# A change to a kernel

A Trainium2 kernel in raw Bass for eight cores. Each change is traced through the code before it is run; then its result is given, and at the end why.

## The inputs

From the reference program:

~~~python
D_MODEL = 1024
BATCH = 8
SEQ = 4096
DEPTH = 1
CTX_LEN = 256
GRID_W = 64
D_RNN = 1024
N_LRU_BLOCKS = 16
LRU_BLOCK = D_RNN // N_LRU_BLOCKS
CONV_W = 4
LRU_C = 8.0
N_HEADS = 16
HEAD_DIM = 64
D_NA = N_HEADS * HEAD_DIM
WIN_R = 8
WIN_C = 16
QBLK_C = 16
KBLK_C = 32
ROPE_BASE = 10000.0
N_EXPERTS = 16
D_EXPERT = 2048
EC_CAPACITY = 2
IN_SIZES = (D_RNN, D_RNN, D_NA, D_NA, D_NA, D_MODEL, D_MODEL)
N_IN = sum(IN_SIZES)
EPS = 1e-6
NEG_INF = -1e30
def setup_inputs(seed: int = 0) -> dict:
    key = jax.random.key(seed)
    ks = jax.random.split(key, 24)
    f32 = jnp.float32
    def nrm(k, shape, fan_in):
        return jax.random.normal(k, shape, f32) * (fan_in ** -0.5)
    def small(k, shape):
        return 0.02 * jax.random.normal(k, shape, f32)
    u = jax.random.uniform(ks[14], (DEPTH, 2, D_RNN), f32, minval=0.9, maxval=0.999)
    p = u ** (1.0 / LRU_C)
    lam = jnp.log(p) - jnp.log1p(-p)
    return {
        'x': jax.random.normal(ks[0], (BATCH, SEQ, D_MODEL), f32),
        'c': jax.random.normal(ks[1], (BATCH, D_MODEL), f32),
        'ctx': jax.random.normal(ks[2], (BATCH, CTX_LEN, D_MODEL), f32),
        'c_ctx': jax.random.normal(ks[3], (D_MODEL,), f32),
        'w_mod': nrm(ks[4], (DEPTH, D_MODEL, 6 * D_MODEL), D_MODEL),
        'b_mod': small(ks[5], (DEPTH, 6 * D_MODEL)),
        'w_in': nrm(ks[6], (DEPTH, D_MODEL, N_IN), D_MODEL),
        'b_in': small(ks[7], (DEPTH, N_IN)),
        'conv_w': nrm(ks[8], (DEPTH, CONV_W, D_RNN), CONV_W),
        'conv_b': small(ks[9], (DEPTH, D_RNN)),
        'lru_wa': nrm(ks[10], (DEPTH, 2, N_LRU_BLOCKS, LRU_BLOCK, LRU_BLOCK), LRU_BLOCK),
        'lru_ba': small(ks[11], (DEPTH, 2, D_RNN)),
        'lru_wi': nrm(ks[12], (DEPTH, 2, N_LRU_BLOCKS, LRU_BLOCK, LRU_BLOCK), LRU_BLOCK),
        'lru_bi': small(ks[13], (DEPTH, 2, D_RNN)),
        'lru_lambda': lam,
        'na_rpb': 0.1 * jax.random.normal(ks[15], (DEPTH, N_HEADS, 2 * WIN_R - 1, 2 * WIN_C - 1), f32),
        'w_proj_rnn': nrm(ks[16], (DEPTH, D_RNN, D_MODEL), D_RNN),
        'w_proj_na': nrm(ks[17], (DEPTH, D_NA, D_MODEL), D_NA),
        'w_out': nrm(ks[18], (DEPTH, D_MODEL, D_MODEL), D_MODEL),
        'w_router': nrm(ks[19], (DEPTH, D_MODEL, N_EXPERTS), D_MODEL),
        'w_exp_gate': nrm(ks[20], (DEPTH, N_EXPERTS, D_MODEL, D_EXPERT), D_MODEL),
        'w_exp_up': nrm(ks[21], (DEPTH, N_EXPERTS, D_MODEL, D_EXPERT), D_MODEL),
        'w_exp_down': nrm(ks[22], (DEPTH, N_EXPERTS, D_EXPERT, D_MODEL), D_EXPERT),
        'final_norm': 1.0 + small(ks[23], (D_MODEL,)),
    }
~~~

## The kernel

This version passes the check below. Parts that the changes do not touch are left out, as marked.

~~~python
import numpy as np
from contextlib import ExitStack
import concourse.bass as bass
import concourse.mybir as mybir
from concourse.bass_utils import run_bass_kernel_spmd
import ml_dtypes
F32 = mybir.dt.float32
BF16 = mybir.dt.bfloat16
I32 = mybir.dt.int32
U16 = mybir.dt.uint16
AF = mybir.ActivationFunctionType
ALU = mybir.AluOpType
D = 1024
NLAT = 4096
# ... lines 15 to 26 left out
    def sb(self, name, n, dtype=F32):
        size = {F32: 4, I32: 4, BF16: 2, U16: 2}[dtype]
        self.off = (self.off + 31) // 32 * 32
        t = self.nc.alloc_sbuf_tensor_at(name, [128, n], dtype, offset=self.off)
        self.off += n * size
        assert self.off <= SB_HI, (name, self.off)
        return t[:, :]
# ... lines 34 to 37 left out
    def wait_ge(self, sem, value):
        if value > self.seen.get(id(sem), 0):
            self.e.wait_ge(sem, value)
            self.seen[id(sem)] = value
def spans(n0, n1, step=512):
    return [(t, min(t + step, n1)) for t in range(n0, n1, step)]
def build_nc():
    nc = bass.Bass("TRN2", target_bir_lowering=False)
    def din(name, shape, dt=F32):
        return nc.dram_tensor(name, list(shape), dt, kind="ExternalInput").ap()
    def dscratch(name, shape, dt):
        return nc.dram_tensor(name, list(shape), dt, kind="Internal").ap()
# ... lines 50 to 83 left out
    out_d = nc.dram_tensor("out", [NLAT, D], F32, kind="ExternalOutput").ap()
# ... lines 85 to 87 left out
    xn2_d = dscratch("xn2_s", [NLAT, D], BF16)
# ... lines 89 to 93 left out
    with es:
# ... lines 95 to 99 left out
        banks = [psum[:, 512 * i:512 * (i + 1)] for i in range(8)]
# ... lines 101 to 106 left out
        mem = Map(nc)
        identf = mem.sb("identf", 128)
        identb = mem.sb("identb", 128, BF16)
        mp = mem.sb("mp", 32)
        epsc = mem.sb("epsc", 2)
# ... lines 112 to 148 left out
        def sp_prep(e, w):
            e.dma_start(out=identf, in_=identf_d).then_inc(c_ident, 16)
# ... lines 151 to 209 left out
        def act_prep(e, w):
            w.wait_ge(s_cpp, 16)
            e.activation(out=s2, in_=cpp, func=AF.Silu).then_inc(a_s2, 1)
            def stat(ti):
                w.wait_ge(s_xin[ti % 4], 16 * (ti // 4 + 1))
                e.activation(out=junk1, in_=xin[ti % 4], func=AF.Square, accum_out=ss[:, ti:ti + 1]).then_inc(a_ss, 1)
                w.wait_ge(a_ss, ti + 1)
                w.wait_ge(c_eps, 2)
                e.activation(out=rstd[:, ti:ti + 1], in_=ss[:, ti:ti + 1], func=AF.Sqrt,
                             bias=epsc[:, 0:1], scale=1.0 / D).then_inc(a_rs, 1)
            stat(0)
            stat(1)
            for ti in range(34):
                if ti + 2 < 34:
                    stat(ti + 2)
                s_ = 1 if ti < 2 else 0
                w.wait_ge(d_mp, 2)
                for k in (0, 1, 2, 3):
                    hb = 0
                    w.wait_ge(p_tr, 2 * ti + hb + 1)
                    e.activation(out=xnTv[:, k, ti * 128:(ti + 1) * 128], in_=banks[2 * (ti % 3) + hb][:, (k % 4) * 128:(k % 4 + 1) * 128],
                                 func=AF.Identity, bias=mpv[:, s_, k:k + 1], scale=mpv[:, s_, 8 + k:9 + k]).then_inc(a_ev, 1)
            for n in BC_ACT:
                w.wait_ge(p_bc, n + 1)
                e.activation(out=modb[:, n * 512:(n + 1) * 512], in_=banks[6 + n % 2][:, :], func=AF.Identity).then_inc(a_bc, 1)
        def dve_prep(e, w):
            e.memset(epsc[:, 0:1], EPS).then_inc(c_eps, 1)
            e.memset(epsc[:, 1:2], 1.0).then_inc(c_eps, 1)
            def norm(ti):
                w.wait_ge(a_rs, ti + 1)
                e.reciprocal(out=rstd[:, ti:ti + 1], in_=rstd[:, ti:ti + 1]).then_inc(d_rc, 1)
                w.wait_ge(d_rc, ti + 1)
                w.wait_ge(p_tr, 2 * (ti - 3))
                e.tensor_scalar(out=xnf[ti % 4], in0=xin[ti % 4], scalar1=rstd[:, ti:ti + 1], scalar2=None,
                                op0=ALU.mult).then_inc(d_xnf, 1)
# ... lines 245 to 249 left out
            for s_ in range(2):
                e.tensor_tensor(out=mpv[:, s_, :], in0=b6v[:, :, s_], in1=bmpp[:, 0:16], op=ALU.add).then_inc(d_rc, 1)
                w.wait_ge(d_rc, 3 + s_)
                e.tensor_scalar(out=mpv[:, s_, 8:16], in0=mpv[:, s_, 8:16], scalar1=1.0, scalar2=None, op0=ALU.add).then_inc(d_mp, 1)
            w.wait_ge(d_mp, 2)
            for ti in range(34):
                if ti + 2 < 34:
                    t2 = ti + 2
                    w.wait_ge(a_rs, t2 + 1)
                    e.reciprocal(out=rstd[:, t2:t2 + 1], in_=rstd[:, t2:t2 + 1]).then_inc(d_rc, 1)
                    w.wait_ge(d_rc, t2 + 3)
                    w.wait_ge(p_tr, 2 * (t2 - 3))
                    e.tensor_scalar(out=xnf[t2 % 4], in0=xin[t2 % 4], scalar1=rstd[:, t2:t2 + 1], scalar2=None,
                                    op0=ALU.mult).then_inc(d_xnf, 1)
                s_ = 1 if ti < 2 else 0
                for k in (4, 5, 6, 7):
                    hb = 1
                    w.wait_ge(p_tr, 2 * ti + hb + 1)
                    e.tensor_scalar(out=xnTv[:, k, ti * 128:(ti + 1) * 128], in0=banks[2 * (ti % 3) + hb][:, (k % 4) * 128:(k % 4 + 1) * 128],
                                    scalar1=mpv[:, s_, 8 + k:9 + k], scalar2=mpv[:, s_, k:k + 1],
                                    op0=ALU.mult, op1=ALU.add).then_inc(d_ev, 1)
                if ti in MOD_AT:
# ... lines 272 to 274 left out
                    e.tensor_tensor(out=modrow[0:2, o:o + 512], in0=banks[7][0:2, :], in1=bmrow[0:2, o:o + 512], op=ALU.add).then_inc(d_mod, 1)
            for n in (4, 5):
                w.wait_ge(p_bc, n + 1)
                e.tensor_scalar(out=modb[:, n * 512:(n + 1) * 512], in0=banks[6 + n % 2][:, :], scalar1=1.0, scalar2=None,
                                op0=ALU.add).then_inc(d_bc, 1)
        mem.off = m_xnT
# ... lines 281 to 340 left out
        def pool_lru(e, w):
            def load(j):
# ... lines 343 to 347 left out
                e.dma_start(out=wlv[:, :, 128:256], in_=win_v[:, :, D + j * 128:D + (j + 1) * 128]).then_inc(s_wl[j % 2], 16)
# ... lines 349 to 354 left out
            for j in range(8):
# ... lines 356 to 358 left out
                e.tensor_tensor(out=IB[1][:, NCTX:TE], in0=IB[0][:, NCTX:TE], in1=IB[1][:, NCTX:TE], op=ALU.add).then_inc(q_h, 1)
# ... lines 360 to 390 left out
        def act_lru(e, w):
            w.wait_ge(s_lc, 80)
            e.activation(out=cneg, in_=lam, func=AF.Exp, scale=-1.0).then_inc(a_lc, 1)
            w.wait_ge(a_lc, 1)
            e.activation(out=cneg, in_=cneg, func=AF.Ln, bias=epsc[:, 1:2], scale=1.0).then_inc(a_lc, 1)
            def in_proj(j):
                w.wait_ge(d_conv, j)
                for t, (t0, t1) in enumerate(ETILES):
                    g = LT["x", j, t]
                    w.wait_ge(p_lt, g + 1)
                    e.activation(out=XIN[:, t0:t1], in_=banks[g % 4][:, 0:t1 - t0], func=AF.Identity,
                                 bias=binl[:, 8 + j:9 + j], scale=1.0).then_inc(a_lt, 1)
                w.wait_ge(d_yb, j - 1)
                for t, (t0, t1) in enumerate(LTILES):
                    g = LT["g", j, t]
                    w.wait_ge(p_lt, g + 1)
                    e.activation(out=GY[j % 2][:, t0 - NCTX:t1 - NCTX], in_=banks[g % 4][:, 0:t1 - t0],
                                 func=AF.Gelu_apprx_tanh, bias=binl[:, j:j + 1], scale=1.0).then_inc(a_lt, 1)
            def gates(j, d_, a_):
# ... lines 410 to 416 left out
                for t, (t0, t1) in enumerate(ETILES):
                    g = LT["z", j, d_, a_, t]
                    w.wait_ge(p_lt, g + 1)
                    e.activation(out=dst[:, t0:t1], in_=banks[g % 4][:, 0:t1 - t0], func=AF.Sigmoid,
                                 bias=lbv[:, d_, a_, j:j + 1], scale=1.0).then_inc(a_lt, 1)
            def exps(j, d_):
# ... lines 423 to 426 left out
                e.activation(out=AA, in_=XR, func=AF.Exp, scale=cnv[:, d_, j:j + 1]).then_inc(a_ex, 1)
                w.wait_ge(a_ex, n + 1)
                e.activation(out=XR, in_=XR, func=AF.Exp, scale=cn2v[:, d_, j:j + 1]).then_inc(a_ex, 1)
                w.wait_ge(a_ex, n + 2)
                e.activation(out=XR, in_=XR, func=AF.Sqrt, bias=epsc[:, 1:2], scale=-1.0).then_inc(a_ex, 1)
            def xcb(j):
# ... lines 433 to 435 left out
                e.activation(out=XCB, in_=XC, func=AF.Identity).then_inc(a_xcb, 1)
# ... lines 437 to 450 left out
        def dve_lru(e, w):
            w.wait_ge(a_lc, 2)
            e.tensor_scalar(out=cneg2, in0=cneg, scalar1=-16.0, scalar2=None, op0=ALU.mult).then_inc(d_lc, 1)
            w.wait_ge(d_lc, 1)
            e.tensor_scalar(out=cneg, in0=cneg, scalar1=-8.0, scalar2=None, op0=ALU.mult).then_inc(d_lc, 1)
            steps = [0]
            def conv(j):
# ... lines 458 to 460 left out
                e.tensor_scalar(out=XC, in0=XIN, scalar1=cwv[:, j, 2:3], scalar2=cb[:, j:j + 1],
                                op0=ALU.mult, op1=ALU.add).then_inc(d_cv, 1)
# ... lines 463 to 478 left out
            def ixc(j):
                for d_ in range(2):
                    w.wait_ge(a_lt, LT["z", j, d_, 1, 8] + 1)
                    w.wait_ge(d_conv, j + 1)
                    e.tensor_tensor(out=IB[d_], in0=IB[d_], in1=XC, op=ALU.mult).then_inc(d_ix, 1)
            def scan(j, d_):
# ... lines 485 to 488 left out
                e.tensor_tensor(out=Ib, in0=Ib, in1=XR, op=ALU.mult).then_inc(d_ir, 1)
                w.wait_ge(d_ir, n + 1)
                if d_ == 0:
                    e.tensor_tensor_scan(out=Ib, data0=AA, data1=Ib, initial=0.0, op0=ALU.mult, op1=ALU.add).then_inc(d_sc, 1)
                else:
                    e.tensor_tensor_scan(out=Ib[:, 0:NCTX][:, ::-1], data0=AA[:, 0:NCTX][:, ::-1], data1=Ib[:, 0:NCTX][:, ::-1],
                                         initial=0.0, op0=ALU.mult, op1=ALU.add).then_inc(d_cv, 1)
                    steps[0] += 1
                    w.wait_ge(d_cv, steps[0])
                    e.tensor_tensor_scan(out=Ib[:, NCTX:TE][:, ::-1], data0=AA[:, NCTX:TE][:, ::-1],
                                         data1=Ib[:, NCTX:TE][:, ::-1], initial=Ib[:, 0:1],
                                         op0=ALU.mult, op1=ALU.add).then_inc(d_sc, 1)
            conv(0)
            for j in range(8):
# ... lines 503 to 510 left out
                e.tensor_tensor(out=YB, in0=IB[1][:, NCTX:TE], in1=GY[j % 2], op=ALU.mult).then_inc(d_yb, 1)
        mem.off = m_xnT
# ... lines 513 to 535 left out
        mem.off = m_vt + 4128
        WV = mem.sb("WV", 8 * 1024, BF16)
        assert mem.off <= m_vt + NVQ * 4128
        mem.off = m_eb
        bvb = mem.sb("bvb", 1024)
        mem.off = m_yn
# ... lines 542 to 606 left out
        for G in range(NU + 8):
            if rot_at(G) is not None:
                MISC.append(("r", rot_at(G)))
            if ytr_at(G) is not None:
# ... lines 611 to 624 left out
        def qk_tile(X):
            hp, i = divmod(X, 17)
            if i == 0:
                return hp, 1, 0, NCTX
            c, which = divmod(i - 1, 2)
            return hp, which, NCTX + 512 * c, NCTX + 512 * (c + 1)
        def sp_na(e, w):
# ... lines 632 to 646 left out
            def load_v(q):
                hp, cb = divmod(q, 4)
# ... lines 649 to 661 left out
            def store_v(j):
                half, ti = divmod(j, 34)
# ... lines 664 to 700 left out
        def pool_na(e, w):
            def load_wq(hp):
                wv_ = wq[hp % 2].rearrange("p (k n) -> p k n", k=8)
                w.wait_ge(p_qk, 17 * (hp - 1))
                for i_, base in enumerate((2 * D, 3 * D)):
# ... lines 706 to 708 left out
            e.dma_start(out=WVv, in_=win_v[:, :, 4 * D:5 * D]).then_inc(s_wv, 16)
            for i in range(4):
                e.memset(VS[i], 1.0).then_inc(q_one, 1)
            def cos(n):
# ... lines 713 to 716 left out
                e.tensor_tensor(out=T1[n % 2], in0=QF[n % 2], in1=CS[k % 3][:, 0:512], op=ALU.mult).then_inc(q_t1, 1)
            def add(n):
                hp, i = divmod(n, 16)
                c, which = divmod(i, 2)
# ... lines 721 to 723 left out
                if which == 0:
                    e.tensor_tensor(out=QR[hp % 2][:, 512 * c:512 * (c + 1)], in0=T1[n % 2], in1=T2[n % 2], op=ALU.add).then_inc(q_rope, 1)
                else:
# ... lines 727 to 729 left out
                    for cb in range(4):
                        k0 = kcol0(cb)
                        ins = e.tensor_tensor(out=kv[:, cb, :, :], in0=t1[:, :, k0:k0 + 32], in1=t2[:, :, k0:k0 + 32], op=ALU.add)
                    ins.then_inc(q_rope, 1)
            for n in range(16):
                cos(n)
                if n:
                    add(n - 1)
            add(15)
# ... lines 739 to 742 left out
            for G in range(NU):
                if G % 48 == 0 and 0 < G // 48 < 7:
                    load_wq(G // 48 + 1)
                if rot_at(G) is not None:
                    cos(rot_at(G))
                if rot_done_at(G) is not None:
                    add(rot_done_at(G))
        def pe_na(e, w):
# ... lines 751 to 765 left out
            def v_proj(j):
                half, ti = divmod(j, 34)
# ... lines 768 to 845 left out
            for G in range(NU + 8):
                if G + 1 < NU:
                    scores(G + 1)
                if G < NU and half_at(G) is not None:
                    qk_half(*half_at(G))
                if rot_at(G) is not None:
# ... lines 852 to 854 left out
                if ytr_at(G) is not None:
                    y_tr(ytr_at(G))
        def act_na(e, w):
            w.wait_ge(s_nc, 32)
            def evac(X):
# ... lines 860 to 862 left out
                if X % 17 == 0:
                    w.wait_ge(p_s, 48 * (hp - 1))
                    e.activation(out=KC[hp % 2], in_=banks[5 + X % 2][:, 0:NCTX], func=AF.Identity,
                                 bias=binn[:, bcol:bcol + 1], scale=1.0).then_inc(a_qk, 1)
                else:
# ... lines 868 to 870 left out
                    e.activation(out=QF[n % 2], in_=banks[5 + X % 2], func=AF.Identity,
                                 bias=binn[:, bcol:bcol + 1], scale=1.0).then_inc(a_qk, 1)
            def bias(i):
                hp, m = divmod(i, 6)
# ... lines 875 to 877 left out
            def es(G):
# ... lines 879 to 881 left out
                if kind == "c":
                    C = 4 * q + i
                    w.wait_ge(p_pv, 2 * C - 2)
                    e.activation(out=EC[C % 2].rearrange("p (h c) -> p h c", h=2), in_=sv, func=AF.Exp, scale=0.125).then_inc(a_es, 1)
                else:
# ... lines 887 to 890 left out
                    e.activation(out=EB[L % 4].rearrange("p (h c) -> p h c", h=2)[:, :, 64 + c0:64 + c1], in_=sv[:, :, c0:c1],
                                 func=AF.Exp, scale=0.125).then_inc(a_es, 1)
            for X in range(17):
                evac(X)
                if X % 3 == 2:
                    bias(X // 3)
            bias(5)
            for G in range(NU):
                es(G)
                if evac_at(G) is not None:
                    evac(evac_at(G))
                hp, u = divmod(G, 48)
                if u % 8 == 1 and hp < 7:
                    bias(6 * hp + 6 + u // 8)
        def dve_na(e, w):
            def sin(n):
# ... lines 907 to 910 left out
                e.tensor_tensor(out=T2[n % 2], in0=banks[7], in1=CS[k % 3][:, 512:1024], op=ALU.mult).then_inc(d_t2, 1)
            def v_evac(j):
# ... lines 913 to 920 left out
                e.tensor_tensor(out=vsv[:, :, 0:64], in0=pvv[:, :, 0, :], in1=bvv[:, :, 0, :], op=ALU.add)
                e.tensor_tensor(out=vsv[:, :, 65:129], in0=pvv[:, :, 1, :], in1=bvv[:, :, 1, :], op=ALU.add).then_inc(d_vp, 1)
            def bias_mult(L):
                q, T = divmod(L, 8)
# ... lines 925 to 929 left out
                if T == 0:
                    e.tensor_tensor(out=ebv[:, :, 128:256], in0=ebv[:, :, 128:256], in1=tab[:, :, 0, 64:192], op=ALU.mult)
                    e.tensor_tensor(out=ebv[:, :, 256:448], in0=ebv[:, :, 256:448], in1=tab[:, :, 1, :], op=ALU.mult).then_inc(d_eb, 1)
                elif T == 7:
                    e.tensor_tensor(out=ebv[:, :, 64:256], in0=ebv[:, :, 64:256], in1=tab[:, :, 2, :], op=ALU.mult)
                    e.tensor_tensor(out=ebv[:, :, 256:384], in0=ebv[:, :, 256:384], in1=tab[:, :, 0, 0:128], op=ALU.mult).then_inc(d_eb, 1)
                else:
                    eb4 = ebv[:, :, 64:448].rearrange("p h (g c) -> p h g c", g=2)
                    e.tensor_tensor(out=eb4, in0=eb4, in1=tab[:, :, 0, :].unsqueeze(2).broadcast_to([128, 2, 2, 192]),
                                    op=ALU.mult).then_inc(d_eb, 1)
            def norm(P):
                F, i = divmod(P, 2)
                b4 = banks[4][:, 0:260].rearrange("p (t c) -> p t c", t=2)
                rd = RD[:, 4 * i:4 * i + 4].rearrange("p (t h) -> p t h", t=2)
                w.wait_ge(p_pv, 2 * P + 2)
                e.reciprocal(out=rd, in_=b4[:, :, 64:66]).then_inc(d_rd, 1)
                w.wait_ge(d_rd, P + 1)
                w.wait_ge(p_yt, F - 1)
                yv = YB4[F % 2][:, 256 * i:256 * i + 256].rearrange("p (t h c) -> p t h c", t=2, h=2)
                e.tensor_tensor(out=yv[:, :, 0, :], in0=b4[:, :, 0:64], in1=rd[:, :, 0:1].broadcast_to([128, 2, 64]), op=ALU.mult)
                e.tensor_tensor(out=yv[:, :, 1, :], in0=b4[:, :, 66:130], in1=rd[:, :, 1:2].broadcast_to([128, 2, 64]),
                                op=ALU.mult).then_inc(d_y, 1)
            def yn(F):
                q, half = divmod(F, 2)
                hp, cb = divmod(q, 4)
# ... lines 955 to 964 left out
            for G in range(NU + 8):
                if local_at(G) is not None:
                    q, T = local_at(G)
                    bias_mult(8 * q + T)
                if rot_done_at(G) is not None:
                    sin(rot_done_at(G))
                if norm_at(G) is not None:
                    norm(norm_at(G))
                if ytr_at(G - 1) is not None:
                    yn(ytr_at(G - 1))
        mem.off = m_xnT
# ... lines 976 to 978 left out
        Wr = mem.sb("Wr", 8 * D, BF16)
        Wn = mem.sb("Wn", 8 * D, BF16)
        Wo = mem.sb("Wo", 8 * D, BF16)
        modb3 = mem.sb("modb3", 4096)
        Wrv = Wr.rearrange("p (k n) -> p k n", k=8)
        Wnv = Wn.rearrange("p (k n) -> p k n", k=8)
        Wov = Wo.rearrange("p (k n) -> p k n", k=8)
# ... lines 986 to 988 left out
        s_mb3 = sem("modb3_in")
# ... lines 990 to 992 left out
        def sp_gate(e, w):
            e.dma_start(out=bing, in_=binpp_d).then_inc(s_bing, 16)
            e.dma_start(out=modb3, in_=modb_d).then_inc(s_mb3, 16)
# ... lines 996 to 1001 left out
        def pool_gate(e, w):
            def load(u):
                w.wait_ge(p_gt, 8 * (u - 1))
                e.dma_start(out=wgc[u % 2].rearrange("p (k n) -> p k n", k=8),
                            in_=win_v[:, :, 5 * D + u * 128:5 * D + (u + 1) * 128]).then_inc(s_wgc[u % 2], 16)
            load(0)
            load(1)
            for dstv, src in ((Wov, wout_d), (Wrv, wpr_d), (Wnv, wpn_d)):
                e.dma_start(out=dstv, in_=src.rearrange("(k p) n -> p k n", p=128)).then_inc(s_w3, 16)
            for u in range(2, 16):
                load(u)
            w.wait_ge(s_w3, 48)
        def pe_gate(e, w):
            for u in range(16):
                wv = wgc[u % 2].rearrange("p (k n) -> p k n", k=8)
                w.wait_ge(s_wgc[u % 2], 16 * (u // 2 + 1))
                for t, (t0, t1) in enumerate(LTILES):
                    n = 8 * u + t
                    w.wait_ge(a_gt, n - 3)
                    for k in range(8):
                        ins = e.matmul(banks[n % 4][:, :], lhsT=wv[:, k, :], rhs=xnTv[:, k, t0:t1], start=(k == 0), stop=(k == 7))
                    ins.then_inc(p_gt, 1)
        def act_gate(e, w):
            w.wait_ge(s_bing, 16)
            for u in range(16):
                w.wait_ge(s_sg[u % 2], 16 * (u // 2))
                for t, (t0, t1) in enumerate(LTILES):
                    n = 8 * u + t
                    w.wait_ge(p_gt, n + 1)
                    e.activation(out=SGB[u % 2][:, t0 - NCTX:t1 - NCTX], in_=banks[n % 4][:, :], func=AF.Sigmoid,
                                 bias=bing[:, 40 + u:41 + u], scale=1.0).then_inc(a_gt, 1)
        def dve_gate(e, w):
            w.wait_ge(s_w3, 48)
            w.wait_ge(s_mb3, 16)
            for k in range(8):
                e.tensor_tensor(out=Wov[:, k, :], in0=Wov[:, k, :], in1=modb3[:, 0:1024], op=ALU.mult).then_inc(d_wo, 1)
        m_w3 = (Wr, Wn, Wo, modb3)
        mem.off = m_persist
        affT = mem.sb("affT", 32 * 16)
        m_aff = mem.off
        wrt = mem.sb("wrt", 128)
        yr = [mem.sb("yr%d" % i, 8 * 512, BF16) for i in range(2)]
        yn = [mem.sb("yn%d" % i, 8 * 512, BF16) for i in range(2)]
        sgr = [mem.sb("sgr%d" % i, 8 * 512, BF16) for i in range(2)]
        sgn = [mem.sb("sgn%d" % i, 8 * 512, BF16) for i in range(2)]
        assert mem.off <= m_xnT
# ... lines 1048 to 1060 stand in the diff
        junk3 = mem.sb("junk3", 1024)
        stA = mem.sb("stA", 16)
        stB = mem.sb("stB", 16)
        assert mem.off <= m_xnT + 56 * 4 + 32 + 2 * 2048 + 2 * 8192
        sh2b = modb3[:, 1024:2048]
        sc2b = modb3[:, 2048:3072]
        wrtv = wrt.rearrange("p (k n) -> p k n", k=8)
        s_wrt = sem("wrt_in")
        s_blk = ring("blk_in", 2)
        s_xt = ring("xt_in", 2)
        p_z, d_z, q_mx = sem("p_z"), sem("d_z"), sem("q_mix")
        p_o, d_x1 = sem("p_out"), sem("d_x1")
        s_x1, s_xn2 = ring("x1_out", 2), ring("xn2_out", 2)
# ... lines 1074 to 1081 stand in the diff
                sl = tb % 2
                w.wait_ge(p_z, 16 * (tb - 1))
                w.wait_ge(d_z, 16 * (tb - 1))
# ... lines 1085 to 1109 stand in the diff
                for k in range(8):
                    ins = e.matmul(banks[6][:, 0:16], lhsT=xTv[:, k, :], rhs=wrtv[:, k, :], start=(k == 0), stop=(k == 7))
# ... lines 1112 to 1230 stand in the diff
        gsl = mem.sb("gsl", 64)
        codeT = mem.sb("codeT", 512)
        cols = mem.sb("cols", 32 * 16 * 5, BF16)
        iot = mem.sb("iot", CAP, U16)
        wcomb = mem.sb("wcomb", 2)
        PM = [mem.sb("PM%d" % i, CAP, BF16) for i in range(6)]
        RS = mem.sb("RS", CAP)
        m_keep = mem.off
        tokc = mem.sb("tokc", 1024, BF16)
        AT = mem.sb("AT", 512)
        A8 = mem.sb("A8", 512)
        CM8 = mem.sb("CM8", 512)
        CU8 = mem.sb("CU8", 512)
        ON8 = mem.sb("ON8", 512)
        Gm = mem.sb("Gm", 128)
        Lm = mem.sb("Lm", 128)
        b8 = mem.sb("b8", 16)
        R1 = mem.sb("R1", 512)
        R2 = mem.sb("R2", 512)
        colsv = cols.rearrange("p (t e c) -> p t e c", t=32, e=16)
        tokcv = tokc.rearrange("p (t e c) -> p t e c", t=32, e=16)
        affTv = affT.rearrange("p (t e) -> p t e", e=16)
        codeTv = codeT.rearrange("p (t e) -> p t e", e=16)
        idxfv = idxf.rearrange("p (e s) -> p e s", s=4)
        gslv = gsl.rearrange("p (e s) -> p e s", s=4)
        idxiv = idxi.rearrange("p (e s) -> p e s", s=4)
        s_c4, s_gl = sem("topk_consts_in"), sem("gl_in")
        q_on = sem("q_ones8")
        d_at, p_at, a_a8 = sem("d_AT"), sem("p_A8"), sem("a_A8")
        d_st, p_ct = sem("d_search"), sem("p_count")
        p_cu, d_cols = sem("p_code"), sem("d_cols")
        d_pm, p_pm = sem("d_onehot"), sem("p_onehot")
        a_rsx, p_ix, d_ix6 = sem("a_slots"), sem("p_slots"), sem("d_slots")
        mem7 = Map(nc)
        mem7.off = m_keep
        g2b = mem7.sb("g2b", 1024)
        XE = [mem7.sb("XE%d" % i, 4 * D, BF16) for i in range(2)]
# ... lines 1268 to 1270 left out
        YE = [mem7.sb("YE%d" % i, D) for i in range(2)]
# ... lines 1272 to 1284 left out
        def load_gu(e, w, ex, half):
            n = 2 * ex + half
            sl = n % 2
            w.wait_ge(p_u, 8 * (n - 1))
            e.dma_start(out=WG[sl].rearrange("p (k n) -> p k n", k=8),
                        in_=wg_d[ex].rearrange("(k p) f -> p k f", p=128)[:, :, half * 1024:(half + 1) * 1024]).then_inc(s_wgu[sl], 16)
            e.dma_start(out=WU[sl].rearrange("p (k n) -> p k n", k=8),
                        in_=wu_d[ex].rearrange("(k p) f -> p k f", p=128)[:, :, half * 1024:(half + 1) * 1024]).then_inc(s_wgu[sl], 16)
        def load_d(e, w, ex, half):
            n = 2 * ex + half
            sl = n % 3
            w.wait_ge(p_dn, 8 * ((n - 3) // 2 + 1))
            e.dma_start(out=WD[sl].rearrange("p (f n) -> p f n", f=8),
                        in_=wd_d[ex].rearrange("(f p) n -> p f n", p=128)[:, half * 8:(half + 1) * 8, :]).then_inc(s_wd[sl], 16)
# ... lines 1299 to 1320 left out
        def idx_fin_act(e, w, ex):
            w.wait_ge(p_pm, 32 * (ex + 1))
            w.wait_ge(p_ix, ex)
            e.activation(out=RS[0:5, :], in_=banks[0][0:5, :], func=AF.Identity).then_inc(a_rsx, 1)
        def idx_fin_pe(e, w, ex):
            w.wait_ge(a_rsx, ex + 1)
            w.wait_ge(d_ix6, 2 * ex)
            for s_ in range(4):
                ins = e.matmul(banks[1][:, 2 * s_:2 * s_ + 2], lhsT=RS[0:5, s_ * 128:(s_ + 1) * 128], rhs=wcomb[0:5, :],
# ... lines 1330 to 1339 left out
        def dve_topk(e, w):
# ... lines 1341 to 1351 left out
            for it in range(ITERS):
                wk = 2.0 ** (-(it + 1))
                step(e.tensor_scalar(out=mid8, in0=lo8, scalar1=wk, scalar2=None, op0=ALU.add))
                step(e.tensor_scalar(out=CM8, in0=A8, scalar1=mid8, scalar2=0.0, op0=ALU.is_ge, op1=ALU.add, accum_out=cnt8[:, 0:1]))
                w.wait_ge(p_ct, it + 1)
                step(e.tensor_scalar(out=tmp8, in0=banks[1][:, 0:1], scalar1=float(CAP) - 0.5, scalar2=wk, op0=ALU.is_ge, op1=ALU.mult))
                step(e.tensor_tensor(out=lo8, in0=lo8, in1=tmp8, op=ALU.add))
            step(e.tensor_scalar(out=CM8, in0=A8, scalar1=lo8, scalar2=0.0, op0=ALU.is_ge, op1=ALU.add, accum_out=cnt8[:, 0:1]))
            w.wait_ge(q_on, 1)
            step(e.tensor_tensor_scan(out=CU8, data0=ON8, data1=CM8, initial=0.0, op0=ALU.mult, op1=ALU.add))
            w.wait_ge(p_ct, ITERS + 1)
            step(e.tensor_copy(out=tmp8, in_=banks[1][:, 0:1]))
            step(e.scalar_tensor_tensor(out=CU8, in0=CU8, scalar=tmp8, in1=CM8, op0=ALU.add, op1=ALU.mult))
            step(e.tensor_scalar(out=CU8, in0=CU8, scalar1=-1.0, scalar2=None, op0=ALU.add))
# ... lines 1366 to 1384 left out
        def pe_topk(e, w):
            w.wait_ge(d_at, 1)
            for q in range(4):
                ins = e.transpose(banks[0][:, q * 128:(q + 1) * 128], AT[:, q * 128:(q + 1) * 128], identf)
# ... lines 1389 to 1397 left out
            for q in range(4):
                ins = e.transpose(banks[2][:, q * 128:(q + 1) * 128], CU8[:, q * 128:(q + 1) * 128], identf)
# ... lines 1400 to 1406 left out
        def act_topk(e, w):
            w.wait_ge(p_at, 1)
            e.activation(out=A8, in_=banks[0][:, :], func=AF.Identity).then_inc(a_a8, 1)
# ... lines 1410 to 1413 left out
        def pool_moe(e, w):
            def gather(ex):
                sl = ex % 2
                xev = XE[sl].rearrange("p (s d) -> p s d", s=4)
                w.wait_ge(d_ix6, 2 * (ex + 1))
                w.wait_ge(p_xt, 8 * (ex - 1))
                for s_ in range(4):
                    e.indirect_dma_start(out=xev[:, s_, :], out_offset=None, in_=xn2_d[:, :],
                                         in_offset=bass.IndirectOffsetOnAxis(ap=idxiv[:, ex, s_:s_ + 1], axis=0)).then_inc(s_xe[sl], 16)
            gather(0)
            for ex in range(NE):
# ... lines 1425 to 1430 left out
                for s_ in range(4):
                    n = 4 * ex + s_
                    w.wait_ge(d_ye, 2 * (n + 1))
                    w.wait_ge(s_ye[(n + 1) % 2], YE0 + 16 * ((n + 1) // 2))
                    e.indirect_dma_start(out=out_d[:, :], out_offset=bass.IndirectOffsetOnAxis(ap=idxiv[:, ex, s_:s_ + 1], axis=0),
                                         in_=YE[n % 2], in_offset=None, compute_op=ALU.add).then_inc(s_ye[n % 2], 16)
# ... lines 1437 to 1441 left out
        def pe_moe(e, w):
            for ex in range(NE):
                sl = ex % 2
                xev = XE[sl].rearrange("p (s d) -> p s d", s=4)
                xtv = XT[sl].rearrange("p (k t) -> p k t", k=8)
                w.wait_ge(s_xe[sl], XE0 + 64 * (ex // 2 + 1))
# ... lines 1448 to 1450 left out
                for k in range(8):
# ... lines 1452 to 1455 left out
                    for s_ in range(4):
                        ins = e.transpose(bkv[:, s_ * 128:(s_ + 1) * 128], xev[:, s_, k * 128:(k + 1) * 128], identb)
# ... lines 1458 to 1460 left out
                for f in range(16):
                    half, fc = divmod(f, 8)
# ... lines 1463 to 1486 left out
                for s_ in range(4):
                    for hf in range(2):
                        w.wait_ge(d_ye, 2 * (4 * ex + s_) + hf - 1)
                        for f in range(16):
                            wdv = WD[(2 * ex + f // 8) % 3].rearrange("p (f n) -> p f n", f=8)
                            ins = e.matmul(banks[6 + hf][:, :], lhsT=HTv[:, f, s_ * 128:(s_ + 1) * 128],
                                           rhs=wdv[:, f % 8, hf * 512:(hf + 1) * 512], start=(f == 0), stop=(f == 15))
                        ins.then_inc(p_dn, 1)
        def act_moe(e, w):
            for ex in range(NE):
                xtv = XT[ex % 2].rearrange("p (k t) -> p k t", k=8)
                w.wait_ge(p_u, 16 * (ex - 1))
                for k in (0, 2, 4, 6):
                    w.wait_ge(p_xt, 8 * ex + k + 1)
                    e.activation(out=xtv[:, k, :], in_=banks[0].bitcast(BF16)[:, 0:512], func=AF.Identity).then_inc(a_xt, 1)
# ... lines 1502 to 1508 left out
        def dve_moe(e, w):
            w.wait_ge(s_g2, 16)
            for ex in range(NE):
# ... lines 1512 to 1516 left out
                for f in range(16):
# ... lines 1518 to 1524 left out
                    e.tensor_tensor(out=HTv[:, f, :], in0=banks[4 + u % 2][:, :], in1=SG[u % 2], op=ALU.mult).then_inc(d_h, 1)
                if ex + 2 < NE:
                    idx_fin_dve(e, w, ex + 2)
                for s_ in range(4):
                    n = 4 * ex + s_
                    w.wait_ge(s_ye[n % 2], YE0 + 16 * (n // 2))
                    for hf in range(2):
                        w.wait_ge(p_dn, 2 * n + hf + 1)
                        e.scalar_tensor_tensor(out=YE[n % 2][:, hf * 512:(hf + 1) * 512], in0=banks[6 + hf][:, :],
                                               scalar=gslv[:, ex, s_:s_ + 1], in1=g2b[:, hf * 512:(hf + 1) * 512],
                                               op0=ALU.mult, op1=ALU.mult).then_inc(d_ye, 1)
        mem.off = m_persist
        fnb = mem.sb("fnb", D)
        xo = [mem.sb("xo%d" % i, D) for i in range(4)]
        yo = [mem.sb("yo%d" % i, D) for i in range(4)]
        junkf = mem.sb("junkf", D)
# ... lines 1541 to 1547 left out
        def sp_final(e, w):
            e.dma_start(out=fnb, in_=fnb_d).then_inc(s_fn, 16)
            for ti in range(32):
                w.wait_ge(d_yo, Y0 + ti - 3)
                e.dma_start(out=xo[ti % 4], in_=out_d[ti * 128:(ti + 1) * 128, :]).then_inc(s_xo[ti % 4], 16)
            for i in range(4):
                w.wait_ge(s_yo[i], YO0 + 128)
        def act_final(e, w):
            for ti in range(32):
                w.wait_ge(s_xo[ti % 4], XO0[ti % 4] + 16 * (ti // 4 + 1))
                e.activation(out=junkf, in_=xo[ti % 4], func=AF.Square, accum_out=sf[:, ti:ti + 1]).then_inc(a_f1, 1)
                w.wait_ge(a_f1, F0 + ti + 1)
                e.activation(out=sf[:, 32 + ti:33 + ti], in_=sf[:, ti:ti + 1], func=AF.Sqrt, bias=epsc[:, 0:1], scale=1.0 / D).then_inc(a_f2, 1)
        def dve_final(e, w):
            w.wait_ge(s_fn, 16)
            for ti in range(32):
                w.wait_ge(a_f2, F0 + ti + 1)
                e.reciprocal(out=sf[:, 32 + ti:33 + ti], in_=sf[:, 32 + ti:33 + ti]).then_inc(d_f3, 1)
                w.wait_ge(d_f3, F3 + ti + 1)
                w.wait_ge(s_yo[ti % 4], YO0 + 16 * (ti // 4))
                e.scalar_tensor_tensor(out=yo[ti % 4], in0=xo[ti % 4], scalar=sf[:, 32 + ti:33 + ti], in1=fnb,
                                       op0=ALU.mult, op1=ALU.mult).then_inc(d_yo, 1)
        def pool_final(e, w):
            for ti in range(32):
                w.wait_ge(d_yo, Y0 + ti + 1)
                e.dma_start(out=out_d[ti * 128:(ti + 1) * 128, :], in_=yo[ti % 4]).then_inc(s_yo[ti % 4], 16)
        with nc.Block() as block:
# ... lines 1575 to 1610 left out
            def _(e):
# ... lines 1612 to 1620 left out
                dve_proj(e, w)
# ... lines 1622 to 1786 left out
~~~

## The check

Each version is built for the chip and then run in the instruction-level simulator with its race detector on. The run must end, and the outputs must be finite and agree with the reference within bounds. A version can fail by a data race, a semaphore race, a deadlock, NaN or inf, wrong values, a read of memory that it has not written, or a refusal by the build. The simulator fills memory that was never written with NaN and refuses most reads of bytes that still belong to an earlier tile.

## Change 1, to the kernel above

~~~diff
--- before.py
+++ after.py
@@ -1048,13 +1048,12 @@
         mem.off = m_xnT
         bing5 = mem.sb("pad_bing", 56)
         mem.off = m_xnT + 56 * 4 + 32 + 2 * 2048 + 2 * 8192 + 3 * 16384 + 16384 + 256
-        M1 = mem.sb("M1", 512)
-        M2 = mem.sb("M2", 512)
-        MX = mem.sb("MX", 8 * 512, BF16)
-        MXv = MX.rearrange("p (k t) -> p k t", k=8)
+        M1 = [mem.sb("M1_%d" % i, 512) for i in range(2)]
+        M2 = [mem.sb("M2_%d" % i, 512) for i in range(2)]
+        MX = [mem.sb("MX%d" % i, 8 * 512, BF16) for i in range(2)]
         xt = [mem.sb("xt%d" % i, 1024) for i in range(2)]
         x1 = [mem.sb("x1_%d" % i, 1024) for i in range(2)]
-        xq = [mem.sb("xq%d" % i, 1024) for i in range(6)]
+        xq = [mem.sb("xq%d" % i, 1024) for i in range(3)]
         mem.off = m_xnT + 256
         xqb = [mem.sb("xqb%d" % i, 1024, BF16) for i in range(2)]
         xqT = [mem.sb("xqT%d" % i, 1024) for i in range(2)]
@@ -1074,8 +1073,9 @@
         a_q1, a_q2, d_q3, d_xq, q_xq, a_xqb = (sem(n) for n in ("a_q_sumsq", "a_q_root", "d_q_rstd", "d_xq", "q_xq", "a_xqb"))
         p_qt, a_qt, d_qt = sem("p_xqT"), sem("a_xqT"), sem("d_xqT")
         p_lg, a_lg, d_lr, d_aff = sem("p_logit"), sem("a_logit"), sem("d_esum"), sem("d_aff")
-        def b_slot(tb, c):
-            return (tb - 1) * 4 + c // 2 if tb >= 1 and c % 2 == 1 else None
+        def b_at(s, lag):
+            return s - lag if 0 <= s - lag < 32 else None
+        NSLOT = 40
         def sp_proj(e, w):
             e.dma_start(out=wrt, in_=wrt_d).then_inc(s_wrt, 16)
             def load_blk(tb):
@@ -1085,25 +1085,48 @@
                 for buf, src in ((yr[sl], yrT_d), (yn[sl], ynT_d), (sgr[sl], sg_d[0]), (sgn[sl], sg_d[1])):
                     e.dma_start(out=buf.rearrange("p (k t) -> p k t", k=8), in_=src[tb]).then_inc(s_blk[sl], 16)
             load_blk(0)
-            for tb in range(8):
-                if tb < 7:
-                    load_blk(tb + 1)
-                for s_ in range(4):
-                    ti = tb * 4 + s_
+            load_blk(1)
+            for s in range(NSLOT):
+                ti = b_at(s, 2)
+                if ti is not None:
                     w.wait_ge(d_x1, 2 * (ti - 1))
                     e.dma_start(out=xt[ti % 2], in_=x_d[ti * 128:(ti + 1) * 128, :]).then_inc(s_xt[ti % 2], 16)
+                if s % 4 == 2 and 0 < s // 4 < 7:
+                    load_blk(s // 4 + 1)
         def pe_proj(e, w):
-            def router(ti):
-                ts = ti % 2
-                xTv = xqT[ts].rearrange("p (k t) -> p k t", k=8)
+            def z(tb, c):
+                sl = tb % 2
+                w.wait_ge(s_blk[sl], 64 * (tb // 2 + 1))
+                for br in range(2):
+                    n = 16 * tb + 2 * c + br
+                    ysrc = (yr if br == 0 else yn)[sl].rearrange("p (k t) -> p k t", k=8)
+                    Wp = Wrv if br == 0 else Wnv
+                    w.wait_ge(d_z, n - 3)
+                    for k in range(8):
+                        ins = e.matmul(banks[n % 4][:, :], lhsT=Wp[:, k, c * 128:(c + 1) * 128], rhs=ysrc[:, k, :],
+                                       start=(k == 0), stop=(k == 7))
+                    ins.then_inc(p_z, 1)
+            def out(ti):
+                tb, s_ = divmod(ti, 4)
+                mxv = MX[tb % 2].rearrange("p (k t) -> p k t", k=8)
+                w.wait_ge(q_mx, 8 * (tb + 1))
+                for hf in range(2):
+                    w.wait_ge(d_x1, 2 * (ti - 1) + hf + 1)
+                    for k in range(8):
+                        ins = e.matmul(banks[4 + hf][:, :], lhsT=mxv[:, k, s_ * 128:(s_ + 1) * 128],
+                                       rhs=Wov[:, k, hf * 512:(hf + 1) * 512], start=(k == 0), stop=(k == 7))
+                    ins.then_inc(p_o, 1)
+            def turn(ti):
                 w.wait_ge(q_xq, ti + 1)
                 w.wait_ge(a_lg, ti)
                 w.wait_ge(d_qt, ti)
                 for hb in range(2):
                     for kk in range(4):
                         ins = e.transpose(banks[6 + hb][:, kk * 128:(kk + 1) * 128],
-                                          xq[ti % 6][:, (hb * 4 + kk) * 128:(hb * 4 + kk + 1) * 128], identf)
+                                          xq[ti % 3][:, (hb * 4 + kk) * 128:(hb * 4 + kk + 1) * 128], identf)
                     ins.then_inc(p_qt, 1)
+            def logits(ti):
+                xTv = xqT[ti % 2].rearrange("p (k t) -> p k t", k=8)
                 w.wait_ge(s_wrt, 16)
                 w.wait_ge(a_qt, ti + 1)
                 w.wait_ge(d_qt, ti + 1)
@@ -1112,119 +1135,125 @@
                 ins.then_inc(p_lg, 1)
             w.wait_ge(s_w3, 48)
             w.wait_ge(d_wo, 8)
-            for tb in range(8):
+            for s in range(NSLOT):
+                tb, p = divmod(s, 4)
+                if tb < 8:
+                    z(tb, 2 * p)
+                if b_at(s, 8) is not None:
+                    logits(b_at(s, 8))
+                if tb < 8:
+                    z(tb, 2 * p + 1)
+                if b_at(s, 4) is not None:
+                    out(b_at(s, 4))
+                if b_at(s, 7) is not None:
+                    turn(b_at(s, 7))
+        def dve_proj(e, w):
+            def mix(tb, c):
                 sl = tb % 2
                 w.wait_ge(s_blk[sl], 64 * (tb // 2 + 1))
-                for c in range(8):
-                    for br in range(2):
-                        n = 16 * tb + 2 * c + br
-                        ysrc = (yr if br == 0 else yn)[sl].rearrange("p (k t) -> p k t", k=8)
-                        Wp = Wrv if br == 0 else Wnv
-                        w.wait_ge(d_z, n - 3)
-                        for k in range(8):
-                            ins = e.matmul(banks[n % 4][:, :], lhsT=Wp[:, k, c * 128:(c + 1) * 128], rhs=ysrc[:, k, :],
-                                           start=(k == 0), stop=(k == 7))
-                        ins.then_inc(p_z, 1)
-                    if b_slot(tb, c) is not None:
-                        router(b_slot(tb, c))
-                w.wait_ge(q_mx, 8 * (tb + 1))
-                for s_ in range(4):
-                    ti = tb * 4 + s_
-                    for hf in range(2):
-                        w.wait_ge(d_x1, 2 * (ti - 1) + hf + 1)
-                        for k in range(8):
-                            ins = e.matmul(banks[4 + hf][:, :], lhsT=MXv[:, k, s_ * 128:(s_ + 1) * 128],
-                                           rhs=Wov[:, k, hf * 512:(hf + 1) * 512], start=(k == 0), stop=(k == 7))
-                        ins.then_inc(p_o, 1)
-            for ti in range(28, 32):
-                router(ti)
-        def dve_proj(e, w):
-            def router(ti):
+                w.wait_ge(q_mx, 8 * tb + c - 1)
+                for br in range(2):
+                    n = 16 * tb + 2 * c + br
+                    gsrc = (sgr if br == 0 else sgn)[sl].rearrange("p (k t) -> p k t", k=8)
+                    w.wait_ge(p_z, n + 1)
+                    e.tensor_tensor(out=(M1 if br == 0 else M2)[c % 2], in0=banks[n % 4][:, :], in1=gsrc[:, c, :], op=ALU.mult).then_inc(d_z, 1)
+            def resid(ti):
+                xs = ti % 2
+                w.wait_ge(s_xt[xs], 16 * (ti // 2 + 1))
+                w.wait_ge(s_x1[xs], 16 * (ti // 2))
+                w.wait_ge(a_q1, ti - 1)
+                for hf in range(2):
+                    w.wait_ge(p_o, 2 * ti + hf + 1)
+                    e.tensor_tensor(out=x1[xs][:, hf * 512:(hf + 1) * 512], in0=banks[4 + hf][:, :],
+                                    in1=xt[xs][:, hf * 512:(hf + 1) * 512], op=ALU.add).then_inc(d_x1, 1)
+            def norm(ti):
+                sa = stA[:, (ti % 8) * 2:(ti % 8) * 2 + 2]
+                w.wait_ge(a_q2, ti + 1)
+                e.reciprocal(out=sa[:, 1:2], in_=sa[:, 1:2]).then_inc(d_q3, 1)
+                w.wait_ge(d_q3, ti + 1)
+                w.wait_ge(p_qt, 2 * (ti - 2))
+                w.wait_ge(a_xqb, ti - 2)
+                e.scalar_tensor_tensor(out=xq[ti % 3], in0=x1[ti % 2], scalar=sa[:, 1:2], in1=sc2b, op0=ALU.mult, op1=ALU.mult).then_inc(d_xq, 1)
+            def turn(ti):
                 w.wait_ge(p_qt, 2 * ti + 2)
                 w.wait_ge(p_lg, ti - 1)
                 e.tensor_copy(out=xqT[ti % 2][:, 512:1024], in_=banks[7][:, :]).then_inc(d_qt, 1)
+            def affinity(ti):
                 sb_ = stB[:, (ti % 8) * 2:(ti % 8) * 2 + 2]
                 w.wait_ge(a_lg, ti + 1)
                 e.reciprocal(out=sb_[:, 1:2], in_=sb_[:, 0:1]).then_inc(d_lr, 1)
                 w.wait_ge(d_lr, ti + 1)
                 e.tensor_scalar(out=affT[:, ti * 16:(ti + 1) * 16], in0=affT[:, ti * 16:(ti + 1) * 16], scalar1=sb_[:, 1:2],
                                 scalar2=None, op0=ALU.mult).then_inc(d_aff, 1)
-            w.wait_ge(s_mb3, 16)
-            for tb in range(8):
-                sl = tb % 2
-                w.wait_ge(s_blk[sl], 64 * (tb // 2 + 1))
-                for c in range(8):
-                    for br in range(2):
-                        n = 16 * tb + 2 * c + br
-                        gsrc = (sgr if br == 0 else sgn)[sl].rearrange("p (k t) -> p k t", k=8)
-                        w.wait_ge(p_z, n + 1)
-                        w.wait_ge(q_mx, 8 * tb + c)
-                        e.tensor_tensor(out=(M1 if br == 0 else M2), in0=banks[n % 4][:, :], in1=gsrc[:, c, :], op=ALU.mult).then_inc(d_z, 1)
-                    if b_slot(tb, c) is not None:
-                        router(b_slot(tb, c))
-                for s_ in range(4):
-                    ti = tb * 4 + s_
-                    xs = ti % 2
-                    sa = stA[:, (ti % 8) * 2:(ti % 8) * 2 + 2]
-                    w.wait_ge(s_xt[xs], 16 * (ti // 2 + 1))
-                    w.wait_ge(s_x1[xs], 16 * (ti // 2))
-                    w.wait_ge(a_q1, ti - 1)
-                    for hf in range(2):
-                        w.wait_ge(p_o, 2 * ti + hf + 1)
-                        e.tensor_tensor(out=x1[xs][:, hf * 512:(hf + 1) * 512], in0=banks[4 + hf][:, :],
-                                        in1=xt[xs][:, hf * 512:(hf + 1) * 512], op=ALU.add).then_inc(d_x1, 1)
-                    w.wait_ge(a_q2, ti + 1)
-                    e.reciprocal(out=sa[:, 1:2], in_=sa[:, 1:2]).then_inc(d_q3, 1)
-                    w.wait_ge(d_q3, ti + 1)
-                    w.wait_ge(p_qt, 2 * (ti - 5))
-                    w.wait_ge(a_xqb, ti - 5)
-                    e.scalar_tensor_tensor(out=xq[ti % 6], in0=x1[xs], scalar=sa[:, 1:2], in1=sc2b, op0=ALU.mult, op1=ALU.mult).then_inc(d_xq, 1)
-            for ti in range(28, 32):
-                router(ti)
+            for s in range(NSLOT + 1):
+                tb, p = divmod(s, 4)
+                if b_at(s, 5) is not None:
+                    norm(b_at(s, 5))
+                if b_at(s, 8) is not None:
+                    turn(b_at(s, 8))
+                if tb < 8:
+                    mix(tb, 2 * p)
+                    mix(tb, 2 * p + 1)
+                if b_at(s, 4) is not None:
+                    resid(b_at(s, 4))
+                if b_at(s, 9) is not None:
+                    affinity(b_at(s, 9))
         def pool_proj(e, w):
-            for tb in range(8):
-                for c in range(8):
-                    w.wait_ge(d_z, 16 * tb + 2 * c + 2)
-                    w.wait_ge(p_o, 8 * tb)
-                    e.tensor_tensor(out=MXv[:, c, :], in0=M1, in1=M2, op=ALU.add).then_inc(q_mx, 1)
-                for s_ in range(4):
-                    ti = tb * 4 + s_
-                    xs = ti % 2
+            for s in range(NSLOT):
+                tb, p = divmod(s, 4)
+                if b_at(s, 5) is not None:
+                    ti = b_at(s, 5)
+                    w.wait_ge(d_xq, ti + 1)
+                    e.tensor_tensor(out=xq[ti % 3], in0=xq[ti % 3], in1=sh2b, op=ALU.add).then_inc(q_xq, 1)
+                if tb < 8:
+                    mxv = MX[tb % 2].rearrange("p (k t) -> p k t", k=8)
+                    w.wait_ge(p_o, 8 * (tb - 1))
+                    for c in (2 * p, 2 * p + 1):
+                        w.wait_ge(d_z, 16 * tb + 2 * c + 2)
+                        e.tensor_tensor(out=mxv[:, c, :], in0=M1[c % 2], in1=M2[c % 2], op=ALU.add).then_inc(q_mx, 1)
+                if b_at(s, 4) is not None:
+                    ti = b_at(s, 4)
                     w.wait_ge(d_x1, 2 * ti + 2)
-                    e.dma_start(out=out_d[ti * 128:(ti + 1) * 128, :], in_=x1[xs]).then_inc(s_x1[xs], 16)
-                    w.wait_ge(d_xq, ti + 1)
-                    e.tensor_tensor(out=xq[ti % 6], in0=xq[ti % 6], in1=sh2b, op=ALU.add).then_inc(q_xq, 1)
+                    e.dma_start(out=out_d[ti * 128:(ti + 1) * 128, :], in_=x1[ti % 2]).then_inc(s_x1[ti % 2], 16)
+                if b_at(s, 6) is not None:
+                    ti = b_at(s, 6)
                     w.wait_ge(a_xqb, ti + 1)
-                    e.dma_start(out=xn2_d[ti * 128:(ti + 1) * 128, :], in_=xqb[xs]).then_inc(s_xn2[xs], 16)
+                    e.dma_start(out=xn2_d[ti * 128:(ti + 1) * 128, :], in_=xqb[ti % 2]).then_inc(s_xn2[ti % 2], 16)
             for xs in range(2):
                 w.wait_ge(s_x1[xs], 256)
                 w.wait_ge(s_xn2[xs], 256)
         def act_proj(e, w):
-            def router(ti):
+            def sumsq(ti):
+                xs = ti % 2
+                sa = stA[:, (ti % 8) * 2:(ti % 8) * 2 + 2]
+                w.wait_ge(d_x1, 2 * ti + 2)
+                w.wait_ge(d_xq, ti - 7)
+                e.activation(out=junk3, in_=x1[xs], func=AF.Square, accum_out=sa[:, 0:1]).then_inc(a_q1, 1)
+                w.wait_ge(a_q1, ti + 1)
+                e.activation(out=sa[:, 1:2], in_=sa[:, 0:1], func=AF.Sqrt, bias=epsc[:, 0:1], scale=1.0 / D).then_inc(a_q2, 1)
+            def cast(ti):
+                xs = ti % 2
+                w.wait_ge(q_xq, ti + 1)
+                w.wait_ge(s_xn2[xs], 16 * (ti // 2))
+                e.activation(out=xqb[xs], in_=xq[ti % 3], func=AF.Identity).then_inc(a_xqb, 1)
+            def turn(ti):
                 w.wait_ge(p_qt, 2 * ti + 1)
                 w.wait_ge(p_lg, ti - 1)
                 e.activation(out=xqT[ti % 2][:, 0:512], in_=banks[6][:, :], func=AF.Identity).then_inc(a_qt, 1)
+            def expo(ti):
                 sb_ = stB[:, (ti % 8) * 2:(ti % 8) * 2 + 2]
                 w.wait_ge(p_lg, ti + 1)
+                w.wait_ge(d_aff, ti - 7)
                 e.activation(out=affT[:, ti * 16:(ti + 1) * 16], in_=banks[6][:, 0:16], func=AF.Exp, accum_out=sb_[:, 0:1]).then_inc(a_lg, 1)
-            for tb in range(8):
-                for c in range(8):
-                    if b_slot(tb, c) is not None:
-                        router(b_slot(tb, c))
-                for s_ in range(4):
-                    ti = tb * 4 + s_
-                    xs = ti % 2
-                    sa = stA[:, (ti % 8) * 2:(ti % 8) * 2 + 2]
-                    w.wait_ge(d_x1, 2 * ti + 2)
-                    w.wait_ge(d_xq, ti - 7)
-                    e.activation(out=junk3, in_=x1[xs], func=AF.Square, accum_out=sa[:, 0:1]).then_inc(a_q1, 1)
-                    w.wait_ge(a_q1, ti + 1)
-                    e.activation(out=sa[:, 1:2], in_=sa[:, 0:1], func=AF.Sqrt, bias=epsc[:, 0:1], scale=1.0 / D).then_inc(a_q2, 1)
-                    w.wait_ge(q_xq, ti + 1)
-                    w.wait_ge(s_xn2[xs], 16 * (ti // 2))
-                    e.activation(out=xqb[xs], in_=xq[ti % 6], func=AF.Identity).then_inc(a_xqb, 1)
-            for ti in range(28, 32):
-                router(ti)
+            for s in range(NSLOT + 1):
+                if b_at(s, 8) is not None:
+                    turn(b_at(s, 8))
+                if b_at(s, 5) is not None:
+                    cast(b_at(s, 5))
+                if b_at(s, 9) is not None:
+                    expo(b_at(s, 9))
+                if b_at(s, 4) is not None:
+                    sumsq(b_at(s, 4))
         mem.off = m_aff
         idxf = mem.sb("idxf", 64)
         idxi = mem.sb("idxi", 64, I32)
~~~

### Trace

1. Hunks in order.
 - Buffers: M1 and M2 become pairs, MX becomes a pair of 8192-byte tiles, and xq goes from 6 to 3 tiles.
 - `b_slot` is replaced by `b_at(s, lag)`, with NSLOT = 40.
 - sp_proj: xt loads move to slot ti+2; block loads for tb 2..7 move to slots 6, 10, .. 26.
 - pe_proj: split into z, out, turn and logits on banks 0-3, 4-5, 6-7 and 6.
 - dve_proj: split into mix, resid, norm, turn and affinity.
 - pool_proj: residual add, two MX adds, x1 store and xn2 store per slot.
 - act_proj: split into turn, cast, expo and sumsq; expo gains `w.wait_ge(d_aff, ti - 7)`.

2. Space. M1 and M2 each gain 512*4 = 2048 bytes, so +4096. MX gains 8*512*2 = 8192. xq loses 3*4096 = 12288. The net is 0 and all sizes are multiples of 32, so the end offset is unchanged and `assert mem.off <= ...` is untouched: the later `mem.off = m_xnT + 256` restarts from a fixed place. No size failure.

3. Is `b_at` complete at the ends? The largest lag, 9, gives ti = 31 at s = 40. DVE and ACT run `range(NSLOT + 1)`, which includes 40. PE's logits (lag 8) end at 39, Pool's xn2 store (lag 6) at 37, and SP's xt load at 33. Every tile gets every stage.

4. Do M1/M2 pairs get overwritten early? With global index g = 8*tb + c, mix waits `q_mx >= g - 1`, so adds 0..g-2 are done. M1[c%2] was last read by add g-2. For tb=1, c=0 the wait is 7, and add 6 is the seventh. Pool waits `d_z >= 2g + 2`, both products. The pairs are safe.

5. Does MX[tb%2] survive until its readers finish? Pool waits `p_o >= 8*(tb-1)`. For tb=2 that is 8: out(0..3), the readers of block 0. Those run in PE slots 4..7, and Pool reaches block 2 in slot 8. out waits `q_mx >= 8*(tb+1)`, reached by Pool slot 4*tb+3. Ordered, and no cycle here.

6. Banks 0-3: z waits `d_z >= n-3`, so product n-4 has been read. The second z of slot s, n = 4s+3, needs d_z 4s, which is mixes through DVE slot s-1. Banks 4-5: out(ti) waits `d_x1 >= 2*(ti-1)+hf+1`, the preceding tile's same half read. Both hold.

7. xq with three tiles: norm(ti) waits `p_qt >= 2*(ti-2)` (transposes of ti-3 finished) and `a_xqb >= ti-2` (cast of ti-3 finished). norm(3) wants p_qt 2, produced by turn(0) in PE slot 7, and norm(3) is in DVE slot 8. No overwrite.

8. x1, xt and xqb: resid(ti) waits the store of ti-2 through `s_x1`, and sumsq(ti-2) through `a_q1 >= ti-1`; norm(ti-2) stands earlier on DVE, in slot ti+3, with the later norm(ti-1)'s wait on `d_q3` between them. xt waits resid(ti-2). cast waits `s_xn2` for ti-2. All three buffers are covered.

9. Block loads: `load_blk(2)` at SP slot 6 waits p_z and d_z of 16, met when DVE leaves slot 3. The xt load before it, ti=4, waits d_x1 6, resid(2) in DVE slot 6, which needs no block 2. No circle.

10. Now the router chain, where a bank is shared: can PE turn, ACT turn and ACT expo all proceed? PE turn(ti) runs in slot ti+7 and keeps `w.wait_ge(a_lg, ti)`: expos 0..ti-1 must be complete, because logits(ti-1) lies in bank 6, which turn(ti) overwrites. `a_lg` is incremented only in expo among the printed lines.
 - ACT: slot S runs turn(S-8), cast(S-5), expo(S-9), sumsq(S-4). So slot S = ti+8 contains turn(ti) first and expo(ti-1) third.
 - ACT turn(ti) begins with `w.wait_ge(p_qt, 2 * ti + 1)`, which only PE turn(ti) supplies.

11. By hand for ti = 0. PE slot 7: turn(0) waits a_lg 0, passes, p_qt becomes 2. ACT slot 8: turn(0) waits p_qt 1, passes, a_qt = 1. DVE slot 8: norm(3), then turn(0) waits p_qt 2, d_qt = 1. PE slot 8: z, then logits(0) waits a_qt 1 and d_qt 1, p_lg = 1. Then z, out(4), then turn(1), which waits q_xq 2 (Pool slot 6), then `a_lg >= 1`. expo(0) has not run: b_at(s, 9) = 0 at s = 9. PE stops here.

12. ACT slot 8 continues: cast(3), then b_at(8, 9) is None, then sumsq(4). ACT slot 9: b_at(9, 8) = 1, so turn(1) comes first and waits `p_qt >= 3`. p_qt is 2, and the third increment is PE's first half of turn(1), blocked on a_lg 1. expo(0) stands in the same ACT slot after turn(1) and cast(4), so it is never reached. PE waits for ACT's expo(0), ACT waits for PE's turn(1).

13. Could one of them be passed? Both waits sit in an engine's own instruction stream, and the Trainium skill's architecture page says each engine has its own instruction stream and program counter, synchronizing only through semaphores; ACT's queue is strict FIFO, so expo(0) cannot move ahead of turn(1). `Map`-style caching in the wait helper skips only values already seen; 1 and 3 are new. The cycle is independent of timing.

14. Why the former order had no such cycle: its ACT router(ti) did the turn copy and then the Exp of the same tile before the next tile's copy, so a_lg ti stood before turn ti. The lag split puts expo(ti-1) behind turn(ti).

15. Remaining places. affinity waits a_lg, and is only starved. stA and stB reuse is guarded by `d_xq >= ti-7` and `d_aff >= ti-7`. Neither yields an earlier fault. New operands are tensor operations on SBUF for Pool, with no PSUM operand, and the adds are the same as in the version that passes, so nothing is illegal there.

16. Weighing: no race, space or operand fault was found before slot 8, while the PE/ACT circle at tile 1 is certain on every schedule. The forecast is that the projection phase stops, with PE at a_lg >= 1 and ACT at p_qt >= 3, and the others starve behind them.

Verdict before the run: it deadlocks (chance of passing: 2 in 100).

### Result

The version deadlocked.

~~~text
DeadlockException: Deadlock detected!
simulate(): machine quiescent with 5 timeline(s) still parked — deadlock:
  Core 0: PE waits for ACT, ACT waits for PE.
  Core 0: PE is stuck at I-12031 (EventSemaphore, just before kernel.py:1125): a_logit (Sem224) is 0 and must be >= 1. ACT I-25938 (Activation, kernel.py:1247) would add 1, but comes 6 instructions after I-25932, where ACT is stuck; 31 more instructions would add to it.
  Core 0: ACT is stuck at I-25932 (EventSemaphore, just before kernel.py:1242): p_xqT (Sem220) is 2 and must be >= 3. PE I-12035 (Matmult, kernel.py:1125) would add 1, but comes 4 instructions after I-12031, where PE is stuck; 61 more instructions would add to it.
  Core 0: SP is stuck at I-36854 (EventSemaphore, just before kernel.py:1093): d_x1 (Sem209) is 10 and must be >= 12. DVE I-30258 (TensorTensor, kernel.py:1167) would add 1, but comes 18 instructions after I-30240, where DVE is stuck; 53 more instructions would add to it.
  Core 0: PL is stuck at I-35037 (EventSemaphore, just before kernel.py:1207): d_xq (Sem217) is 4 and must be >= 5. DVE I-30242 (TensorScalarPtr, kernel.py:1176) would add 1, but comes 2 instructions after I-30240, where DVE is stuck; 27 more instructions would add to it.
  Core 0: DVE is stuck at I-30240 (EventSemaphore, just before kernel.py:1176): p_xqT (Sem220) is 2 and must be >= 4. PE I-12035 (Matmult, kernel.py:1125) would add 1, but comes 4 instructions after I-12031, where PE is stuck; 61 more instructions would add to it.
~~~

## Trying a fix

Steps 10 to 12 found this fault: PE is stuck in turn(1) with a_logit 0 and needing 1, and ACT in its own turn(1) with p_xqT 2 and needing 3. The repair must put expo(ti-1) before turn(ti) in ACT's slot.

~~~diff
--- before.py
+++ after.py
@@ -1247,10 +1247,10 @@
                 e.activation(out=affT[:, ti * 16:(ti + 1) * 16], in_=banks[6][:, 0:16], func=AF.Exp, accum_out=sb_[:, 0:1]).then_inc(a_lg, 1)
             for s in range(NSLOT + 1):
+                if b_at(s, 9) is not None:
+                    expo(b_at(s, 9))
                 if b_at(s, 8) is not None:
                     turn(b_at(s, 8))
                 if b_at(s, 5) is not None:
                     cast(b_at(s, 5))
-                if b_at(s, 9) is not None:
-                    expo(b_at(s, 9))
                 if b_at(s, 4) is not None:
                     sumsq(b_at(s, 4))
~~~

expo(ti) in ACT slot ti+9 needs logits(ti), which PE issues in slot ti+8 before turn(ti+1), so a_lg reaches ti+1 and PE goes on. ACT slot ti+8 before it needs only out(ti+4), which PE also issues before that turn, and norm(ti+3), which needs turn(ti). No count or space changes. The risk is a race in the buffer pairs that the stop hid; the waits on them trace as sufficient. Chance of passing: 89 in 100.

The patched version passed the check.

The run confirms that the circle is gone and that no second fault stood behind it; it was not run on a chip. The patch cures the fault and gives up no part of the change, though ACT's `turn` and `cast` now stand behind `expo`'s wait.

"must put expo(ti-1) before turn(ti) in ACT's slot" is too strict: the two need not share a slot. The sentence that slot ti+8 "needs only out(ti+4)" and norm(ti+3) leaves out waits: `cast(ti+3)` also waits for Pool's `q_xq` and for an earlier store through `s_xn2`, `sumsq(ti+4)` for `resid(ti+4)`, and the patched slot begins with `expo(ti-1)`, which waits for `logits(ti-1)`.

## Why change 1 failed

The rule comes from the code and the Trainium skill's PSUM and architecture pages: each engine has its own instruction stream, and ScalarE's queue is strict FIFO, so an increment behind a blocked wait cannot come until that wait passes. Before the change, ACT's `router(ti)` did the copy and the Exp of one tile together, which kept `expo`'s work ahead of the next copy. A chip would hang too; that is not run.

The trace in hindsight. The forecast was right, and steps 10 to 12 decided it. Two labels are wrong, and neither bears on the forecast. Step 1 calls Pool's first add the residual add, but it adds the shift `sh2b` to `xq`; the residual add is DVE's `resid`. Step 13 calls the caching `Map`-style, but the caching is the `seen` table of the helper that defines `wait_ge`, while `Map` places the SBUF tensors. Step 7's arithmetic also explains the DVE line of the message: `norm(4)` needs `p_qt` 2*(4-2) = 4. Step 16's forecast that the others starve is borne out for SP, Pool and DVE. The patched version's run agrees with steps 2 to 9 and 15 on space, pairs, banks and block loads. No step rested on left-out lines for the finding.

To carry over. When a loop is software-pipelined with a lag per stage, check on each engine that runs both stages, for the tiles that follow each other in a shared buffer such as a PSUM bank, that the stage freeing the buffer is issued before the stage that waits for the next tile to fill it.
